# A change to a kernel

A Trainium2 kernel in Tile. Each change is traced through the code before it is run; then its result is given, and at the end why.

## The inputs

From the reference program:

~~~python
D_MODEL = 1024
BATCH = 1
SEQ = 512
DEPTH = 2
CTX_LEN = 256
GRID_W = 64
N_EVEN = (DEPTH + 1) // 2
N_ODD = DEPTH // 2
EPS = 1e-6
RET_HEADS = 4
RET_HEAD_DIM = D_MODEL // 8
RET_W = RET_HEADS * RET_HEAD_DIM
RET_CHUNK = 128
ROPE_BASE = 10000.0
ROPE_PAIRS = (RET_HEAD_DIM // 8, 3 * RET_HEAD_DIM // 16, 3 * RET_HEAD_DIM // 16)
CONV_CH = D_MODEL // 2
CONV_K = 31
EVEN_IN = 4 * RET_W + 2 * CONV_CH
EVEN_MIX = RET_W + CONV_CH
POOL_CH = D_MODEL // 2
POOL_WINDOWS = (2, 4, 8, 16)
POOL_GROUPS = len(POOL_WINDOWS)
POOL_GC = POOL_CH // POOL_GROUPS
SG_CH = D_MODEL // 2
SG_GROUPS = 4
SG_GC = SG_CH // SG_GROUPS
SG_CHUNK = 128
ODD_IN = POOL_CH + 2 * SG_CH
ODD_MIX = POOL_CH + SG_CH
D_FF = ((8 * D_MODEL // 3 + 255) // 256) * 256
kernel_name = 'hybrid_retention_conformer_pool_gmlp_prefix_dit'
_first_inputs = setup_inputs
_narrow_inputs = setup_inputs
~~~

The reference program's inputs, by name, type and shape:

~~~text
x: float32 [1, 512, 1024]
c: float32 [1, 1024]
ctx: float32 [1, 256, 1024]
c_ctx: float32 [1024]
ada_w: float32 [2, 1024, 6144]
ada_b: float32 [2, 6144]
norm_w: float32 [2, 2, 1024]
even_w_in: float32 [1, 1024, 3072]
even_w_out: float32 [1, 1024, 1024]
ret_decay_logit: float32 [1, 2, 4]
conv_dw_w: float32 [1, 31, 512]
conv_ln_w: float32 [1, 512]
conv_ln_b: float32 [1, 512]
odd_w_in: float32 [1, 1024, 1536]
odd_w_out: float32 [1, 1024, 1024]
pool_w: float32 [1, 4, 128, 128]
pool_scale: float32 [1, 512]
sg_ln_w: float32 [1, 512]
sg_ln_b: float32 [1, 512]
sg_w: float32 [1, 4, 128, 128]
sg_b: float32 [1, 4, 128]
ffn_w_gate: float32 [2, 1024, 2816]
ffn_w_up: float32 [2, 1024, 2816]
ffn_w_down: float32 [2, 2816, 1024]
final_norm_w: float32 [1024]
~~~

## The kernel

This version passes the check below. Parts that the changes do not touch are left out, as marked.

~~~python
from contextlib import ExitStack
import numpy as np
import concourse.bass as bass
import concourse.tile as tile
from concourse import mybir
from concourse._compat import with_exitstack
F32 = mybir.dt.float32
F32R = mybir.dt.float32r
BF16 = mybir.dt.bfloat16
AF = mybir.ActivationFunctionType
ALU = mybir.AluOpType
AX = mybir.AxisListType
P = 128
D = 1024
KD = 8
T = 512
C = 256
DEPTH = 2
NH = 4
CONV_K = 31
DFF = 2816
EPS = 1e-6
WINDOWS = (2, 4, 8, 16)
GRID_W = 64
HALVES = (slice(0, 256), slice(256, 512))
PAIRS = (16, 24, 24)
URGENT = 3000
AHEAD = 1500
EVEN_RATE = 0.2
ADA_RATE = 0.25
# ... lines 31 to 38 stand in the diff
V_NORM = 96
V_FIN = 128
V_CLW = 136
V_CLB = 140
V_PSC = 144
V_CW = 148
V_N = 272
K_ID = 0
K_EDGE = 128
K_LW = 154
K_N = 160
def edge_cols():
    cols = []
    for w in WINDOWS:
# ... lines 53 to 55 left out
        lo = np.clip(t - left, 0, T - 1)
        hi = np.clip(t + right, 0, T - 1)
# ... lines 58 to 60 left out
def shape_constants():
# ... lines 62 to 71 left out
    for lt in range(2):
# ... lines 73 to 84 left out
    ac = angles(np.arange(C), z, z)
    a = ax.T
    rope = [np.concatenate([np.cos(a), np.cos(a)], 0), np.concatenate([-np.sin(a), np.sin(a)], 0)]
    for f in (np.concatenate([np.cos(ac), np.cos(ac)], 1), np.concatenate([-np.sin(ac), np.sin(ac)], 1)):
        rope += [f[:P], f[P:]]
    rope.append(np.broadcast_to(np.arange(T), (P, T)))
    rope = np.ascontiguousarray(np.concatenate(rope, 1).astype(np.float32))
    return k, lin, rope
@with_exitstack
def trunk_kernel(ctx: ExitStack, tc: tile.TileContext, A, out: bass.AP):
    nc = tc.nc
    const = ctx.enter_context(tc.tile_pool(name="const", bufs=1))
# ... lines 97 to 103 stand in the diff
    def nm(s):
        cnt[0] += 1
        return f"{s}{cnt[0]}"
    def slot(dt=F32, cols=T):
        return act.tile([P, cols], dt, name=nm("a"), tag="act")
    def bank(kind="g"):
        pool = psum.get(kind, psum["g"])
        return pool.tile([P, 512], F32, name=nm("p" + kind), tag="p")
    def psum_pool(name, bufs):
        return tc.tile_pool(name=name, bufs=bufs, space=bass.MemoryType.PSUM)
    def sm(cols, tag, dt=F32):
        return small.tile([P, cols], dt, name=nm("s"), tag=tag)
    latest = [None]
    def noted(op):
        def f(**kw):
            latest[0] = op(**kw).ins
        return f
    TT = noted(nc.vector.tensor_tensor)
    TS = noted(nc.vector.tensor_scalar)
    STT = noted(nc.vector.scalar_tensor_tensor)
    ACT = nc.scalar.activation
# ... lines 125 to 133 stand in the diff
    ones = const.tile([P, P], F32, name="ones")
# ... lines 135 to 146 stand in the diff
    def place(piece):
        at = latest[0]
        if pace["place"]:
            with tc.issue_after(at):
                piece()
        else:
            piece()
        latest[0] = at
    def tick(us):
        if filler:
            pace["due"] += us * pace["rate"]
            while filler and pace["due"] >= filler[0][0]:
                cost, piece = filler.pop(0)
# ... lines 160 to 163 left out
    def drain(keep=0):
        while len(filler) > keep:
            place(filler.pop(0)[1])
    def split_w(raw, cols):
        hi = whl.tile([P, 1024], F32R, name=nm("wh"), tag="wh")
        lo = whl.tile([P, 1024], F32R, name=nm("wl"), tag="wl")
        ACT(out=hi[:, :cols], in_=raw, func=AF.Copy)
        nc.vector.tensor_tensor(out=lo[:, :cols], in0=raw, in1=hi[:, :cols].bitcast(F32), op=ALU.subtract)
        return hi, lo
    def load_w(w, k0, kn, c0, cn):
        per = 1024 // cn
        res = []
        with tc.high_priority(offset=AHEAD):
            for a in range(0, kn, per):
                n = min(kn - a, per)
                raw = wraw.tile([P, 1024], F32, name=nm("raw"), tag="raw")
                r0 = (k0 + a) * P
                nc.sync.dma_start(out=raw[:, :n * cn].rearrange("p (k c) -> p k c", c=cn),
                                  in_=w[r0:r0 + n * P, c0:c0 + cn].rearrange("(k p) c -> p k c", p=P))
                hi, lo = split_w(raw[:, :n * cn], n * cn)
# ... lines 184 to 189 stand in the diff
        with tc.high_priority(offset=AHEAD):
            for a, tag in ((0, "wh"), (2, "wl")):
                raw = whl.tile([P, 1024], F32, name=nm("wf"), tag=tag)
                r0 = (k0 + a) * P
                nc.sync.dma_start(out=raw.rearrange("p (k c) -> p k c", c=512),
                                  in_=w[r0:r0 + 2 * P, c0:c0 + 512].rearrange("(k p) c -> p k c", p=P))
                res += [raw[:, :512], raw[:, 512:]]
        return res
    def mm1(ps, L, R, first, last):
        nc.tensor.matmul(ps, L, R, start=first, stop=last)
        tick(4 * R.shape[1] / 2400)
    def out_proj(w, k0, rhs, gate, parts):
        W = [load_raw(w, k0, c0) for c0 in (0, 512)]
        for c in parts:
            for d in range(KD):
                s = slice((d % 4) * P, (d % 4 + 1) * P)
                ps = bank()[:, :c.stop - c.start]
                for k in range(4):
                    mm1(ps, W[d // 4][k][:, s], rhs[k][:, c], k == 0, k == 3)
                STT(out=xT[d][:, c], in0=ps, scalar=gate[:, d:d + 1], in1=xT[d][:, c], op0=ALU.mult, op1=ALU.add)
    def split(src, cols=T, hi_eng="act"):
        hi = slot(F32R)
        lo = slot(F32R)
        if hi_eng == "act":
            ACT(out=hi[:, :cols], in_=src, func=AF.Copy)
        else:
            nc.vector.tensor_copy(out=hi[:, :cols], in_=src)
        TT(out=lo[:, :cols], in0=src, in1=hi[:, :cols].bitcast(F32), op=ALU.subtract)
        return hi[:, :cols], lo[:, :cols]
    def mm3(ps, L, R, first, last):
        (lh, ll), (rh, rl) = L, R
        nc.tensor.matmul(ps, lh, rl, start=first, stop=False)
        nc.tensor.matmul(ps, lh, rh, start=False, stop=False)
        nc.tensor.matmul(ps, ll, rh, start=False, stop=last)
        tick(3 * rh.shape[1] / 2400)
    def gemm(w, kn, c0, ntile, rhs, evac, k0=0):
        cn = ntile * P
        per = 1024 // cn
        ps = [bank() for _ in range(ntile)]
# ... lines 229 to 239 left out
        W = load_w(w, 0, KD, c0, 512)
# ... lines 241 to 251 left out
    def gemm_last(w, k0, rhs, gate):
        W = [load_w(w, k0, 4, c0, 512) for c0 in (0, 512)]
        for c in HALVES:
            for d in range(KD):
                s = slice((d % 4) * P, (d % 4 + 1) * P)
                ps = bank()
                for k in range(4):
                    hi, lo = W[d // 4][k]
                    mm3(ps[:, :256], (hi[:, s], lo[:, s]), (rhs[k][0][:, c], rhs[k][1][:, c]), k == 0, k == 3)
                STT(out=xT[d][:, c], in0=ps[:, :256], scalar=gate[:, d:d + 1], in1=xT[d][:, c],
                    op0=ALU.mult, op1=ALU.add)
    def gemm_acc(w, k0, kn, rhs, gate):
        for half in range(2):
            def ev(i, ps):
# ... lines 266 to 301 stand in the diff
        res = []
        for k in range(KD):
            t = tiles[k] if in_place else slot()
            TT(out=t[:, :n], in0=tiles[k], in1=pb, op=ALU.mult)
            res.append(t[:, :n])
        return res
    def modulated(t, acol, scol, dst=None):
        n = t.shape[1]
        ACT(out=t, in_=t, func=AF.Identity, scale=acol, bias=scol)
        if dst is None and n == T:
            return split(t, n)
        if dst is None:
            both = slot(F32R)
            dst = both[:, :n], both[:, n:2 * n]
        ACT(out=dst[0], in_=t, func=AF.Copy)
        TT(out=dst[1], in0=t, in1=dst[0].bitcast(F32), op=ALU.subtract)
        return dst
# ... lines 319 to 329 left out
        o = V_NORM + (2 * l + i) * 8
        STT(out=a, in0=scale, scalar=1.0, in1=vec[:, o:o + 8], op0=ALU.add, op1=ALU.mult)
        return a
    mods = {}
    araw = [None]
    def row_dot(raw, row, dst, last=True):
        STT(out=raw if last else dump, in0=raw, scalar=1.0, in1=row, op0=ALU.mult, op1=ALU.mult, accum_out=dst)
    def ada(l, m):
        acc = const.tile([P, KD], F32, name=nm("acc"))
        md = const.tile([P, KD], F32, name=nm("mod"))
# ... lines 340 to 346 stand in the diff
                if d == KD - 1:
                    o = V_ADAB + 48 * l + 8 * m
                    TT(out=md, in0=acc, in1=vec[:, o:o + 8], op=ALU.add)
            return f
        return [(1.2, piece(d)) for d in range(KD)]
    def even_start(pool):
        w_in = A["even_w_in"]
# ... lines 354 to 360 stand in the diff
            return raws
        crow = []
        for i in range(2):
# ... lines 364 to 415 stand in the diff
            ACT(out=t, in_=ps[4 + i], func=AF.Sigmoid)
# ... lines 417 to 439 stand in the diff
        for i in range(4):
            u = dpool.tile([P, PW], F32, name=f"u{i}")
            nc.vector.memset(u[:, :W2], 0.0)
# ... lines 443 to 448 stand in the diff
                    cv[i] = slot()
                wcol = cwc[:, i * CONV_K + j:i * CONV_K + j + 1]
                src = up[i][:, j:j + T]
                if j == 0:
                    ACT(out=cv[i], in_=src, func=AF.Copy, scale=wcol)
# ... lines 454 to 493 stand in the diff
            nc.sync.dma_start(out=rope_x[i], in_=A["rope"][:, i * T:(i + 1) * T])
        nc.sync.dma_start(out=rope_c, in_=A["rope"][:, 2 * T:2 * T + 2 * C])
        trow = slot()
        nc.sync.dma_start(out=trow, in_=A["rope"][:, 2 * T + 2 * C:])
        lin = dpool.tile([P, 896], F32, name="lin")
        nc.sync.dma_start(out=lin, in_=A["lin"])
        def rope(ps, n, cosT, sinT):
            a = slot()
            b = slot()
            ACT(out=b[0:64, :n], in_=ps[64:128, :n], func=AF.Copy)
            ACT(out=b[64:128, :n], in_=ps[0:64, :n], func=AF.Copy)
            TT(out=a[:, :n], in0=ps[:, :n], in1=cosT, op=ALU.mult)
# ... lines 506 to 511 stand in the diff
            s = slice(i * P, (i + 1) * P)
            ps = bank()
# ... lines 514 to 519 stand in the diff
            ps = bank()
            for k in range(KD):
                mm3(ps, (hc[k][0][:, s], hc[k][1][:, s]), W[k], k == 0, k == KD - 1)
            a = slot()
            b = slot()
            pv, av, bv = (t.rearrange("p (h f e) -> p h f e", h=NH, f=2) for t in (ps, a, b))
            for f in range(2):
                ACT(out=bv[:, :, f, :], in_=pv[:, :, 1 - f, :], func=AF.Copy)
            for t, src, o in ((a, ps, 0), (b, b, 2 * P)):
                tab = rope_c[:, o + j * P:o + (j + 1) * P].unsqueeze(1).broadcast_to([P, NH, P])
                TT(out=t.rearrange("p (h e) -> p h e", h=NH), in0=src.rearrange("p (h e) -> p h e", h=NH),
# ... lines 531 to 546 stand in the diff
            ps = bank()
            for k in range(KD):
                mm3(ps, (hc[k][0][:, s], hc[k][1][:, s]), W[k], k == 0, k == KD - 1)
            vd = [slot() for _ in range(2)]
            for d in range(2):
                for h in range(NH):
                    hs = slice(h * P, (h + 1) * P)
                    ACT(out=vd[d][:, hs], in_=ps[:, hs], func=AF.Copy, scale=lw[:, j, d, h:h + 1])
            vc.append(vd)
        scl = float(P) ** -0.5
        S = []
        for g in range(2):
            ps = bank()
            for h in range(2 * g, 2 * g + 2):
                hs = slice(h * P, (h + 1) * P)
                for d in range(2):
                    o = (h % 2) * 256 + d * P
                    for j in range(2):
                        nc.tensor.matmul(ps[:, o:o + P], kc[j][:, hs], vc[j][d][:, hs], start=(j == 0), stop=(j == 1))
# ... lines 566 to 581 stand in the diff
            TS(out=t2[:, mid], in0=lin[:, mid], scalar1=1.0, scalar2=nlg[:, 4 + h:5 + h], op0=ALU.add, op1=ALU.mult)
            STT(out=t2[:, mid], in0=lin[:, mid], scalar=lg[:, h:h + 1], in1=t2[:, mid], op0=ALU.mult, op1=ALU.min)
            ACT(out=t2[:, mid], in_=t2[:, mid], func=AF.Exp)
# ... lines 585 to 650 stand in the diff
        a = scale_vec(mods[(1, 1)], 1, 0)
        hx, second = norm_mod_x(a, mods[(1, 0)])
        bcr = [slot() for _ in range(3)]
        for i in range(3):
            nc.scalar.dma_start(out=bcr[i], in_=A["rows"][i:i + 1, :].partition_broadcast(P))
        sgw = slot()
        nc.scalar.dma_start(out=sgw, in_=A["sg_wT"])
        plw = slot()
        nc.scalar.dma_start(out=plw.rearrange("p (g d) -> p g d", g=4),
                            in_=A["pool_w"].rearrange("g c d -> c g d"))
# ... lines 661 to 766 left out
    with tc.tile_pool(name="start", bufs=1) as pool, psum_pool("psS", 8) as psum["g"]:
        even = even_start(pool)
    with psum_pool("psEg", 4) as psum["g"], psum_pool("psEm", 4) as psum["m"]:
        with tc.tile_pool(name="even", bufs=1) as pool:
# ... lines 771 to 773 left out
    with tc.tile_pool(name="ada", bufs=1) as pool:
        araw[0] = pool
# ... lines 776 to 781 left out
        drain()
    with tc.tile_pool(name="odd", bufs=1) as pool:
# ... lines 784 to 786 left out
        with tc.high_priority(offset=URGENT):
# ... lines 788 to 801 left out
    def cols(v):
        return v.reshape(-1, P).T
    vec = np.concatenate([
        cols(f["ada_b"]), cols(f["norm_w"]), cols(f["final_norm_w"]), cols(f["conv_ln_w"][0]),
        cols(f["conv_ln_b"][0]), cols(f["pool_scale"][0]),
        f["conv_dw_w"][0].T.reshape(4, P, CONV_K).transpose(1, 0, 2).reshape(P, 4 * CONV_K),
    ], 1)
    kst, lin, rope = shape_constants()
# ... lines 810 to 829 left out
    A = {n: nc.dram_tensor(f"in_{n}", a.shape, F32, kind="ExternalInput").ap() for n, a in arrays.items()}
# ... lines 831 to 835 left out
~~~

## The check

Each version is built for the chip and then run in the instruction-level simulator with its race detector on. The run must end, and the outputs must be finite and agree with the reference within bounds. A version can fail by a data race, a semaphore race, a deadlock, NaN or inf, wrong values, a read of memory that it has not written, or a refusal by the build. The simulator fills memory that was never written with NaN and refuses most reads of bytes that still belong to an earlier tile. Tile gives a tile its slot at its first write; tiles of one tag take their slots in the order in which the code first writes them, while other ready work may be reordered; a deadlock over slots is found when the kernel is built.

## Change 1, to the kernel above

~~~diff
--- before.py
+++ after.py
@@ -31,8 +31,23 @@
 PLACE_EVEN = False
 PLACE_FFN = True
 START_BUFS = 6
-LAG = 3
-OWN = 3
+ACT_SLOTS = 46
+WARM0 = 1
+WARM1 = 0
+WARM2 = 0
+HOLD = 3
+AR_BUFS = 3
+R_ENG = 'act'
+PE_TAPS = 12
+LATE = 9
+CUTS = (1, 8, 12)
+ADAS = (2, 1, 1, 2)
+FIRST0 = 28
+PE_EVERY = 1
+TAKES = (1, 1, 1, 1, 2)
+DEEP = 2
+KEEP = 36
+ADA_AT = 3
 BANKS_G = 6
 PIECES = (8, 6, 4, 4)
 V_ADAB = 0
@@ -97,7 +112,7 @@
     xres = ctx.enter_context(tc.tile_pool(name="xres", bufs=1))
     wraw = ctx.enter_context(tc.tile_pool(name="wraw", bufs=4))
     whl = ctx.enter_context(tc.tile_pool(name="whl", bufs=5))
-    act = ctx.enter_context(tc.tile_pool(name="act", bufs=45))
+    act = ctx.enter_context(tc.tile_pool(name="act", bufs=ACT_SLOTS))
     small = ctx.enter_context(tc.tile_pool(name="small", bufs=4))
     psum = {}
     cnt = [0]
@@ -125,9 +140,7 @@
     GTS = nc.gpsimd.tensor_scalar
     GTT = nc.gpsimd.tensor_tensor
     vec = const.tile([P, V_N], F32, name="vec")
-    nc.scalar.dma_start(out=vec, in_=A["vec"])
     kst = const.tile([P, K_N], F32, name="kst")
-    nc.scalar.dma_start(out=kst, in_=A["kst"])
     lgz = const.tile([P, 8], F32, name="lgz")
     nc.scalar.dma_start(out=lgz, in_=A["ret_decay_logit"].partition_broadcast(P))
     ident = kst[:, K_ID:K_ID + P]
@@ -135,12 +148,17 @@
     nc.vector.memset(ones, 1.0)
     mhalf = const.tile([P, 4], F32, name="mhalf")
     nc.vector.memset(mhalf, -0.5)
+    eps = const.tile([P, 1], F32, name="eps")
+    nc.vector.memset(eps, EPS)
+    first = const.tile([P, 4], F32, name="first")
+    ACT(out=first, in_=mhalf, func=AF.Silu)
     dump = const.tile([P, D], BF16, name="dump")
     xT = []
     for k in range(KD):
         x = xres.tile([P, T], F32, name=f"x{k}")
         nc.sync.dma_start(out=x, in_=A["xT"][k * P:(k + 1) * P, :])
         xT.append(x)
+    nc.sync.dma_start(out=kst, in_=A["kst"])
     cbx = const.tile([P, D], F32, name="cbx")
     filler = []
     pace = {"rate": 0.0, "due": 0.0, "place": PLACE_EVEN}
@@ -184,6 +202,16 @@
                 for k in range(n):
                     s = slice(k * cn, (k + 1) * cn)
                     res.append((hi[:, s], lo[:, s]))
+        return res
+    def load_slots(w, k0, c0):
+        res = []
+        with tc.high_priority(offset=AHEAD):
+            for a in range(0, KD, 2):
+                raw = wraw.tile([P, 1024], F32, name=nm("raw"), tag="raw")
+                r0 = (k0 + a) * P
+                nc.sync.dma_start(out=raw.rearrange("p (k c) -> p k c", c=512),
+                                  in_=w[r0:r0 + 2 * P, c0:c0 + 512].rearrange("(k p) c -> p k c", p=P))
+                res += [split(raw[:, :512]), split(raw[:, 512:])]
         return res
     def load_raw(w, k0, c0):
         res = []
@@ -266,36 +294,44 @@
                 d = half * 4 + i
                 STT(out=xT[d], in0=ps, scalar=gate[:, d:d + 1], in1=xT[d], op0=ALU.mult, op1=ALU.add)
             gemm(w, kn, half * 512, 4, rhs, ev, k0=k0)
-    def rstd_bcast(ss, mean_scale, diag=None):
+    def rstd_diag(ss, mean_scale, eng="dve"):
         n = ss.shape[1]
         nt = n // P
         p4 = bank("m")
         for j in range(nt):
             nc.tensor.matmul(p4[:, j:j + 1], ss[:, j * P:(j + 1) * P], ones[:, 0:1], start=True, stop=True)
-        v = sm(4, "v")
-        TS(out=v[:, :nt], in0=p4[:, :nt], scalar1=mean_scale, scalar2=EPS, op0=ALU.mult, op1=ALU.add)
+        v = sm(4, "v")[:, :nt]
+        if eng == "act":
+            ACT(out=v, in_=p4[:, :nt], func=AF.Identity, scale=mean_scale, bias=eps)
+        else:
+            TS(out=v, in0=p4[:, :nt], scalar1=mean_scale, scalar2=EPS, op0=ALU.mult, op1=ALU.add)
         r = sm(4, "r")
-        nc.gpsimd.tensor_tensor(out=r[:, :nt], in0=v[:, :nt], in1=mhalf[:, :nt], op=ALU.pow)
+        nc.gpsimd.tensor_tensor(out=r[:, :nt], in0=v, in1=mhalf[:, :nt], op=ALU.pow)
         dg = slot()
         for j in range(nt):
             dj = dg[:, j * P:(j + 1) * P]
-            if diag != "act":
+            if eng == "act":
+                ACT(out=dj, in_=ident, func=AF.Copy, scale=r[:, j:j + 1])
+            else:
                 TS(out=dj, in0=ident, scalar1=r[:, j:j + 1], scalar2=None, op0=ALU.mult)
-            else:
-                ACT(out=dj, in_=ident, func=AF.Copy, scale=r[:, j:j + 1])
-        pb = bank("m")
-        nc.tensor.matmul(pb[:, :n], ones, dg[:, :n], start=True, stop=True)
-        return pb[:, :n]
+        return dg[:, :n]
+    def spread(dg, kind="m"):
+        pb = bank(kind)[:, :dg.shape[1]]
+        nc.tensor.matmul(pb, ones, dg, start=True, stop=True)
+        return pb
+    def rstd_bcast(ss, mean_scale, eng="dve"):
+        return spread(rstd_diag(ss, mean_scale, eng))
     def sumsq(tiles):
         n = tiles[0].shape[1]
-        ss = None
+        sums = []
         for t in tiles:
-            q = slot()
-            ACT(out=q[:, :n], in_=t, func=AF.Square)
-            if ss is not None:
-                TT(out=q[:, :n], in0=ss[:, :n], in1=q[:, :n], op=ALU.add)
-            ss = q
-        return ss[:, :n]
+            q = slot()[:, :n]
+            ACT(out=q, in_=t, func=AF.Square)
+            if len(sums) == 2:
+                TT(out=q, in0=sums.pop(0), in1=q, op=ALU.add)
+            sums.append(q)
+        TT(out=sums[1], in0=sums[0], in1=sums[1], op=ALU.add)
+        return sums[1]
     def normed(tiles, in_place=False):
         n = tiles[0].shape[1]
         pb = rstd_bcast(sumsq(tiles), 1.0 / D)
@@ -340,7 +376,7 @@
         mods[(l, m)] = md
         def piece(d):
             def f():
-                raw = araw[0].tile([P, D], F32, name=nm("ar"), tag="ar", bufs=2)
+                raw = araw[0].tile([P, D], F32, name=nm("ar"), tag="ar", bufs=AR_BUFS)
                 r0 = m * D + d * P
                 nc.sync.dma_start(out=raw, in_=A["ada_wT"][l, r0:r0 + P, :])
                 row_dot(raw, cbx, acc[:, d:d + 1])
@@ -354,7 +390,10 @@
         def load_ada(k):
             raws = []
             for m in range(2):
-                raw = pool.tile([P, D], F32, name=nm("ar"), tag="ar", bufs=START_BUFS)
+                if k < HOLD:
+                    raw = pool.tile([P, D], F32, name=nm("ar"), tag="ar", bufs=START_BUFS)
+                else:
+                    raw = whl.tile([P, D], F32, name=nm("ar"), tag=("wh", "wl")[m])
                 r0 = m * D + k * P
                 nc.sync.dma_start(out=raw, in_=A["ada_wT"][0, r0:r0 + P, :])
                 raws.append(raw)
@@ -364,52 +403,121 @@
             cr = pool.tile([P, D], F32, name=nm("ar"), tag="ar", bufs=START_BUFS)
             nc.gpsimd.dma_start(out=cr[0:1, :], in_=A["c2"][i:i + 1, :])
             crow.append(cr)
-        raws = [load_ada(0)]
-        ssx = sumsq(xT)
+        raws = []
+        wrs = []
+        def load_wr(k):
+            wr = wraw.tile([P, D], F32, name=nm("raw"), tag="raw")
+            nc.sync.dma_start(out=wr, in_=w_in[k * P:(k + 1) * P, 2048:3072])
+            wrs.append(wr)
+        cacc = const.tile([P, 2, KD], F32, name="cacc")
+        acol = const.tile([P, KD], F32, name="acol")
+        xacc = const.tile([P, 2, KD], F32, name="xacc")
+        adab = vec[:, V_ADAB:V_ADAB + 16].rearrange("p (m d) -> p m d", m=2)
         cbc = pool.tile([P, D], F32, name="cbc")
-        for i, cb in enumerate((cbx, cbc)):
+        hx = []
+        last_act = None
+        def warm(n, rhs):
+            ps = bank()
+            for _ in range(n):
+                nc.tensor.matmul(ps[:, :256], ones, rhs[:, :256], start=True, stop=True)
+        def c_rows(i, cb):
             for j in range(2):
                 s = slice(j * T, (j + 1) * T)
                 ps = bank()
                 nc.tensor.matmul(ps, ones[0:1, :], crow[i][0:1, s], start=True, stop=True)
-                ACT(out=cb[:, s], in_=ps, func=AF.Silu)
-        pb = rstd_bcast(ssx, 1.0 / D, "dve")
-        cacc = const.tile([P, 2, KD], F32, name="cacc")
-        acol = const.tile([P, KD], F32, name="acol")
-        xacc = const.tile([P, 2, KD], F32, name="xacc")
-        adab = vec[:, V_ADAB:V_ADAB + 16].rearrange("p (m d) -> p m d", m=2)
+                yield lambda s=s, ps=ps: ACT(out=cb[:, s], in_=ps, func=AF.Silu)
+        def dots(k, m):
+            row_dot(raws[k][m], cbx, xacc[:, m, k:k + 1], last=False)
+        def cols(k):
+            TT(out=xacc[:, :, k:k + 1], in0=xacc[:, :, k:k + 1], in1=adab[:, :, k:k + 1], op=ALU.add)
+            STT(out=acol[:, k:k + 1], in0=xacc[:, 1, k:k + 1], scalar=1.0, in1=vec[:, V_NORM + k:V_NORM + k + 1],
+                op0=ALU.add, op1=ALU.mult)
+        def hi_of(src):
+            hi = slot(F32R)
+            nonlocal last_act
+            last_act = ACT(out=hi, in_=src, func=AF.Copy).ins
+            return hi
+        def lo_of(src, hi):
+            lo = slot(F32R)
+            TT(out=lo, in0=src, in1=hi.bitcast(F32), op=ALU.subtract)
+            return lo
         def ctx_dots(k):
             for m in range(2):
                 row_dot(raws[k][m], cbc, cacc[:, m, k:k + 1])
-        hx = []
-        ps = [bank() for _ in range(8)]
-        for k in range(KD):
-            wr = wraw.tile([P, D], F32, name=nm("raw"), tag="raw")
-            nc.sync.dma_start(out=wr, in_=w_in[k * P:(k + 1) * P, 2048:3072])
-            if k:
-                raws.append(load_ada(k))
-            for m in range(2):
-                row_dot(raws[k][m], cbx, xacc[:, m, k:k + 1], last=False)
-            TT(out=xacc[:, :, k:k + 1], in0=xacc[:, :, k:k + 1], in1=adab[:, :, k:k + 1], op=ALU.add)
-            STT(out=acol[:, k:k + 1], in0=xacc[:, 1, k:k + 1], scalar=1.0, in1=vec[:, V_NORM + k:V_NORM + k + 1],
-                op0=ALU.add, op1=ALU.mult)
-            t = slot()
-            TT(out=t, in0=xT[k], in1=pb, op=ALU.mult)
-            hx.append(modulated(t, acol[:, k:k + 1], xacc[:, 0, k:k + 1]))
-            if k < OWN:
-                hi, lo = split_w(wr, D)
-                W = [(hi[:, :T], lo[:, :T]), (hi[:, T:], lo[:, T:])]
-            else:
-                W = [split(wr[:, :T]), split(wr[:, T:])]
-            for i in (4, 5, 6, 7, 0, 1, 2, 3):
-                hi, lo = W[i // 4]
-                s = slice((i % 4) * P, (i % 4 + 1) * P)
-                mm3(ps[i], (hi[:, s], lo[:, s]), hx[k], k == 0, k == KD - 1)
-            if k >= LAG:
-                ctx_dots(k - LAG)
-        for k in range(KD - LAG, KD):
-            ctx_dots(k)
-        TT(out=cacc, in0=cacc, in1=adab, op=ALU.add)
+        raws.append(load_ada(0))
+        nc.sync.dma_start(out=vec, in_=A["vec"])
+        load_wr(0)
+        with tc.manual_schedule(engines={mybir.EngineType.DVE, mybir.EngineType.Activation, mybir.EngineType.PE}):
+            sums = []
+            for k in range(KD):
+                q = slot()
+                ACT(out=q, in_=xT[k], func=AF.Square)
+                warm(WARM0, xT[k])
+                if len(sums) == 2:
+                    TT(out=q, in0=sums.pop(0), in1=q, op=ALU.add)
+                sums.append(q)
+                if k == 4:
+                    rows = list(c_rows(0, cbx))
+            for f in rows:
+                f()
+            TT(out=sums[1], in0=sums[0], in1=sums[1], op=ALU.add)
+            p4 = bank()
+            for j in range(4):
+                nc.tensor.matmul(p4[:, j:j + 1], sums[1][:, j * P:(j + 1) * P], ones[:, 0:1], start=True, stop=True)
+            dots(0, 0)
+            v = sm(4, "v")
+            TS(out=v, in0=p4[:, :4], scalar1=1.0 / D, scalar2=EPS, op0=ALU.mult, op1=ALU.add)
+            r = sm(4, "r")
+            nc.gpsimd.tensor_tensor(out=r, in0=v, in1=mhalf, op=ALU.pow)
+            rows = list(c_rows(1, cbc))
+            warm(WARM1, xT[0])
+            dots(0, 1)
+            dg = slot()
+            for j in range(4):
+                dj = dg[:, j * P:(j + 1) * P]
+                if j % 2:
+                    ACT(out=dj, in_=ident, func=AF.Copy, scale=r[:, j:j + 1])
+                else:
+                    TS(out=dj, in0=ident, scalar1=r[:, j:j + 1], scalar2=None, op0=ALU.mult)
+            pb = bank()
+            nc.tensor.matmul(pb, ones, dg, start=True, stop=True)
+            warm(WARM2, xT[0])
+            cols(0)
+            rb = slot()
+            ps = [bank() for _ in range(8)]
+            for k in range(KD):
+                wh = [hi_of(wrs[k][:, :T]), hi_of(wrs[k][:, T:])]
+                if k:
+                    dots(k, 1)
+                    cols(k)
+                else:
+                    W = [(wh[0], lo_of(wrs[k][:, :T], wh[0]))]
+                t = slot()
+                TT(out=t, in0=xT[k], in1=rb if k else pb, op=ALU.mult)
+                ACT(out=t, in_=t, func=AF.Identity, scale=acol[:, k:k + 1], bias=xacc[:, 0, k:k + 1])
+                th = hi_of(t)
+                if k:
+                    W = [(wh[0], lo_of(wrs[k][:, :T], wh[0]))]
+                else:
+                    ACT(out=rb, in_=pb, func=AF.Copy)
+                W.append((wh[1], lo_of(wrs[k][:, T:], wh[1])))
+                if k < KD - 1:
+                    raws.append(load_ada(k + 1))
+                    load_wr(k + 1)
+                    if k:
+                        dots(k + 1, 0)
+                hx.append((th, lo_of(t, th)))
+                if k == 0:
+                    dots(1, 0)
+                for i in (4, 5, 6, 7, 0, 1, 2, 3):
+                    hi, lo = W[i // 4]
+                    s = slice((i % 4) * P, (i % 4 + 1) * P)
+                    mm3(ps[i], (hi[:, s], lo[:, s]), hx[k], k == 0, k == KD - 1)
+                if k == 0:
+                    for f in rows:
+                        f()
+            held = latest[0]
+            held_act = last_act
         us = []
         for i in range(4):
             t = slot()
@@ -417,23 +525,19 @@
             us.append(t)
         for i in range(4):
             TT(out=us[i], in0=ps[i], in1=us[i], op=ALU.mult)
-        return hx, us, cacc
-    def even_layer(dpool, hx, us, cacc):
+        def ctx_cols():
+            with tc.issue_after(held):
+                for k in range(KD):
+                    ctx_dots(k)
+            TT(out=cacc, in0=cacc, in1=adab, op=ALU.add)
+            return cacc
+        return hx, us, ctx_cols, held, held_act
+    def even_layer(dpool, hx, us, ctx_cols, held, held_act):
         araw[0] = dpool
         w_in = A["even_w_in"]
         w_out = A["even_w_out"]
         W2 = CONV_K // 2
         PW = T + 2 * W2
-        cT = []
-        for k in range(0, KD, 2):
-            c = slot()
-            nc.sync.dma_start(out=c.rearrange("p (k t) -> p k t", k=2),
-                              in_=A["ctxT"][k * P:(k + 2) * P, :].rearrange("(k p) t -> p k t", p=P))
-            cT += [c[:, :C], c[:, C:]]
-        ac = const.tile([P, KD], F32, name="ac")
-        STT(out=ac, in0=cacc[:, 1, :], scalar=1.0, in1=vec[:, V_NORM:V_NORM + 8], op0=ALU.add, op1=ALU.mult)
-        tcx = normed(cT, True)
-        hc = [modulated(tcx[k], ac[:, k:k + 1], cacc[:, 0, k:k + 1]) for k in range(KD)]
         cwc = vec[:, V_CW:V_CW + 4 * CONV_K]
         cv = [None] * 4
         up = []
@@ -443,6 +547,33 @@
             nc.vector.memset(u[:, W2 + T:], 0.0)
             ACT(out=u[:, W2:W2 + T], in_=us[i], func=AF.Copy)
             up.append(u)
+        if PE_TAPS:
+            cwh = const.tile([P, CONV_K], F32R, name="cwh")
+            ACT(out=cwh, in_=cwc[:, :CONV_K], func=AF.Copy)
+            cwl = const.tile([P, CONV_K], F32, name="cwl")
+            TT(out=cwl, in0=cwc[:, :CONV_K], in1=cwh.bitcast(F32), op=ALU.subtract)
+            uh, ul = (dpool.tile([P, 896], F32R, name=n, tag="dm", bufs=2)[:, :PW] for n in ("uh", "ul"))
+            ACT(out=uh, in_=up[0], func=AF.Copy)
+            TT(out=ul, in0=up[0], in1=uh.bitcast(F32), op=ALU.subtract)
+            pcv = bank("m")
+        pe_left = list(range(0, PE_TAPS, 2))
+        def pe_taps(n):
+            for _ in range(min(n, len(pe_left))):
+                j0 = pe_left.pop(0)
+                js = range(j0, min(PE_TAPS, j0 + 2))
+                dg = slot(F32R)
+                for n, j in enumerate(js):
+                    for o, col in ((0, cwh.bitcast(F32)), (P, cwl)):
+                        ACT(out=dg[:, 2 * P * n + o:2 * P * n + o + P], in_=ident, func=AF.Copy, scale=col[:, j:j + 1])
+                for n, j in enumerate(js):
+                    d = slice(2 * P * n, 2 * P * n + P), slice(2 * P * n + P, 2 * P * n + 2 * P)
+                    first, last = j == 0, j == PE_TAPS - 1
+                    nc.tensor.matmul(pcv, dg[:, d[0]], ul[:, j:j + T], start=first, stop=False)
+                    nc.tensor.matmul(pcv, dg[:, d[0]], uh[:, j:j + T], start=False, stop=False)
+                    nc.tensor.matmul(pcv, dg[:, d[1]], uh[:, j:j + T], start=False, stop=last)
+            if n and PE_TAPS and not pe_left and cv[0] is None:
+                cv[0] = slot()
+                ACT(out=cv[0], in_=pcv, func=AF.Copy)
         def tap(i, j):
             def f():
                 if j == 0:
@@ -454,40 +585,40 @@
                 else:
                     STT(out=cv[i], in0=src, scalar=wcol, in1=cv[i], op0=ALU.mult, op1=ALU.add)
             return f
-        filler.extend((0.6, tap(i, j)) for j in range(CONV_K) for i in range(4))
-        filler.extend(ada(0, 2))
-        pace["rate"] = EVEN_RATE
-        lg = const.tile([P, 8], F32, name="lg")
-        z1 = sm(8, "z1")
-        TS(out=z1, in0=lgz, scalar1=-1.0, scalar2=None, op0=ALU.mult)
-        TT(out=z1, in0=z1, in1=lgz, op=ALU.min)
-        e = sm(8, "z2")
-        ACT(out=e, in_=z1, func=AF.Exp)
-        d2 = sm(8, "z3")
-        GTS(out=d2, in0=e, scalar1=2.0, scalar2=None, op0=ALU.add)
-        nc.vector.reciprocal(out=d2, in_=d2)
-        sv = sm(8, "z4")
-        GTT(out=sv, in0=e, in1=d2, op=ALU.mult)
-        s2 = sm(8, "z5")
-        GTT(out=s2, in0=sv, in1=sv, op=ALU.mult)
-        pl = sm(8, "z6")
-        GTS(out=pl, in0=s2, scalar1=2.0 / 17, scalar2=2.0 / 15, op0=ALU.mult, op1=ALU.add)
-        for n in (13, 11, 9, 7, 5, 3, 1):
-            GTT(out=pl, in0=pl, in1=s2, op=ALU.mult)
-            GTS(out=pl, in0=pl, scalar1=2.0 / n, scalar2=None, op0=ALU.add)
-        GTT(out=pl, in0=pl, in1=sv, op=ALU.mult)
-        STT(out=lg, in0=lgz, scalar=0.0, in1=pl, op0=ALU.min, op1=ALU.subtract)
-        nlg = const.tile([P, 8], F32, name="nlg")
-        GTS(out=nlg, in0=lg, scalar1=-1.0, scalar2=None, op0=ALU.mult)
-        lw = const.tile([P, 2, 2, 4], F32, name="lw")
-        for lt in range(2):
-            for d in range(2):
-                k0 = K_LW + 2 * lt + d
-                GTS(out=lw[:, lt, d, :], in0=lg[:, 4 * d:4 * d + 4], scalar1=kst[:, k0:k0 + 1], scalar2=None,
-                   op0=ALU.mult)
-        ACT(out=lw, in_=lw, func=AF.Exp)
-        xb = const.tile([P, 4], F32, name="xb")
-        GTS(out=xb, in0=lg[:, 4:8], scalar1=float(T - 1), scalar2=None, op0=ALU.mult)
+        with tc.issue_after(held), tc.issue_after(held_act):
+            lg = const.tile([P, 8], F32, name="lg")
+            z1 = sm(8, "z1")
+            TS(out=z1, in0=lgz, scalar1=-1.0, scalar2=None, op0=ALU.mult)
+            TT(out=z1, in0=z1, in1=lgz, op=ALU.min)
+            z0 = sm(8, "z0")
+            TS(out=z0, in0=lgz, scalar1=0.0, scalar2=None, op0=ALU.min)
+            e = sm(8, "z2")
+            ACT(out=e, in_=z1, func=AF.Exp)
+            d2 = sm(8, "z3")
+            GTS(out=d2, in0=e, scalar1=2.0, scalar2=None, op0=ALU.add)
+            nc.vector.reciprocal(out=d2, in_=d2)
+            sv = sm(8, "z4")
+            GTT(out=sv, in0=e, in1=d2, op=ALU.mult)
+            s2 = sm(8, "z5")
+            GTT(out=s2, in0=sv, in1=sv, op=ALU.mult)
+            pl = sm(8, "z6")
+            GTS(out=pl, in0=s2, scalar1=-2.0 / 17, scalar2=-2.0 / 15, op0=ALU.mult, op1=ALU.add)
+            for n in (13, 11, 9, 7, 5, 3, 1):
+                GTT(out=pl, in0=pl, in1=s2, op=ALU.mult)
+                GTS(out=pl, in0=pl, scalar1=-2.0 / n, scalar2=None, op0=ALU.add)
+            GTT(out=pl, in0=pl, in1=sv, op=ALU.mult)
+            GTT(out=lg, in0=z0, in1=pl, op=ALU.add)
+            nlg = const.tile([P, 8], F32, name="nlg")
+            GTS(out=nlg, in0=lg, scalar1=-1.0, scalar2=None, op0=ALU.mult)
+            lw = const.tile([P, 2, 2, 4], F32, name="lw")
+            for lt in range(2):
+                for d in range(2):
+                    k0 = K_LW + 2 * lt + d
+                    GTS(out=lw[:, lt, d, :], in0=lg[:, 4 * d:4 * d + 4], scalar1=kst[:, k0:k0 + 1], scalar2=None,
+                       op0=ALU.mult)
+            ACT(out=lw, in_=lw, func=AF.Exp)
+            xb = const.tile([P, 4], F32, name="xb")
+            GTS(out=xb, in0=lg[:, 4:8], scalar1=float(T - 1), scalar2=None, op0=ALU.mult)
         rope_x = [slot() for _ in range(2)]
         rope_c = slot()
         for i in range(2):
@@ -506,6 +637,43 @@
             TT(out=b[:, :n], in0=b[:, :n], in1=sinT, op=ALU.mult)
             TT(out=a[:, :n], in0=a[:, :n], in1=b[:, :n], op=ALU.add)
             return a
+        Q = []
+        def ev_q(i, ps):
+            Q.append(rope(ps, T, rope_x[0], rope_x[1]))
+            pe_taps(PE_EVERY)
+        W = load_slots(w_in, 0, 0)
+        for i in range(NH):
+            s = slice(i * P, (i + 1) * P)
+            ps = bank()
+            for k in range(KD):
+                mm3(ps, (W[k][0][:, s], W[k][1][:, s]), hx[k], k == 0, k == KD - 1)
+            ev_q(i, ps)
+        cT = []
+        for k in range(0, KD, 2):
+            c = slot()
+            nc.sync.dma_start(out=c.rearrange("p (k t) -> p k t", k=2),
+                              in_=A["ctxT"][k * P:(k + 2) * P, :].rearrange("(k p) t -> p k t", p=P))
+            cT += [c[:, :C], c[:, C:]]
+        cacc = ctx_cols()
+        taps = [(0.6, tap(i, j)) for j in range(CONV_K) for i in range(1, 4)]
+        late = [(0.6, tap(0, j)) for j in range(PE_TAPS, CONV_K)]
+        for n, piece in enumerate(late):
+            taps.insert(FIRST0 + n * 4, piece)
+        for n, piece in enumerate(ada(0, 2)):
+            taps.insert(20 + n * (ADA_AT + 1), piece)
+        filler.extend(taps)
+        pace["rate"] = EVEN_RATE
+        sg = []
+        def ev_g(i, ps):
+            t = slot()
+            ACT(out=t, in_=ps, func=AF.Silu)
+            sg.append(t)
+            pe_taps(PE_EVERY)
+        gemm(w_in, KD, 1536, 4, hx, ev_g)
+        ac = const.tile([P, KD], F32, name="ac")
+        STT(out=ac, in0=cacc[:, 1, :], scalar=1.0, in1=vec[:, V_NORM:V_NORM + 8], op0=ALU.add, op1=ALU.mult)
+        tcx = normed(cT, True)
+        hc = [modulated(tcx[k], ac[:, k:k + 1], cacc[:, 0, k:k + 1]) for k in range(KD)]
         W = load_w(w_in, 0, KD, 512, 512)
         kx = []
         for i in range(NH):
@@ -514,6 +682,7 @@
             for k in range(KD):
                 mm3(ps, (W[k][0][:, s], W[k][1][:, s]), hx[k], k == 0, k == KD - 1)
             kx.append(rope(ps, T, rope_x[0], rope_x[1]))
+            pe_taps(PE_EVERY)
         kc = []
         for j in range(2):
             s = slice(j * P, (j + 1) * P)
@@ -531,16 +700,9 @@
                    in1=tab, op=ALU.mult)
             TT(out=a, in0=a, in1=b, op=ALU.add)
             kc.append(a)
+            pe_taps(PE_EVERY)
+        pe_taps(16)
         W = load_w(w_in, 0, KD, 1024, 512)
-        vt = []
-        for j in range(4):
-            s = slice(j * P, (j + 1) * P)
-            ps = bank()
-            for k in range(KD):
-                mm3(ps, (hx[k][0][:, s], hx[k][1][:, s]), W[k], k == 0, k == KD - 1)
-            v = slot()
-            ACT(out=v, in_=ps, func=AF.Copy)
-            vt.append(v)
         vc = []
         for j in range(2):
             s = slice(j * P, (j + 1) * P)
@@ -566,16 +728,6 @@
             t = slot()
             ACT(out=t, in_=ps, func=AF.Copy, scale=scl)
             S += [t[:, :256], t[:, 256:]]
-        Q = []
-        def ev_q(i, ps):
-            Q.append(rope(ps, T, rope_x[0], rope_x[1]))
-        W = load_w(w_in, 0, KD, 0, 512)
-        for i in range(NH):
-            s = slice(i * P, (i + 1) * P)
-            ps = bank()
-            for k in range(KD):
-                mm3(ps, (W[k][0][:, s], W[k][1][:, s]), hx[k], k == 0, k == KD - 1)
-            ev_q(i, ps)
         def decay(h):
             t2 = dpool.tile([P, 896], F32, name=nm("dm"), tag="dm", bufs=2)
             mid = slice(384, 512)
@@ -585,66 +737,162 @@
             ACT(out=t2[:, 512:], in_=lin[:, 512:], func=AF.Exp, scale=lg[:, h:h + 1])
             ACT(out=t2[:, :384], in_=lin[:, :384], func=AF.Exp, scale=nlg[:, 4 + h:5 + h], bias=nlg[:, 4 + h:5 + h])
             return t2
+        def inter_exp(h, d):
+            x = slot()
+            if d == 0:
+                ACT(out=x, in_=trow, func=AF.Exp, scale=lg[:, h:h + 1], bias=lg[:, h:h + 1])
+            else:
+                ACT(out=x, in_=trow, func=AF.Exp, scale=nlg[:, 4 + h:5 + h], bias=xb[:, h:h + 1])
+            return [x]
+        def inter_mul(h, xi):
+            for x in xi:
+                TT(out=x, in0=x, in1=Q[h], op=ALU.mult)
+        dx = [decay(0), decay(1)]
+        xi = [inter_exp(0, 0) + inter_exp(0, 1)]
+        inter_mul(0, xi[0])
+        vt = []
+        for j in range(4):
+            s = slice(j * P, (j + 1) * P)
+            ps = bank()
+            for k in range(KD):
+                mm3(ps, (hx[k][0][:, s], hx[k][1][:, s]), W[k], k == 0, k == KD - 1)
+            v = slot()
+            ACT(out=v, in_=ps, func=AF.Copy)
+            vt.append(v)
         def conv_norm():
             pmn = bank("m")
             for i in range(4):
                 nc.tensor.matmul(pmn, ones, cv[i], start=(i == 0), stop=(i == 3))
+            yield
             xc = []
             for i in range(4):
                 t = slot()
                 STT(out=t, in0=pmn, scalar=-1.0 / 512, in1=cv[i], op0=ALU.mult, op1=ALU.add)
                 xc.append(t)
-            pb = rstd_bcast(sumsq(xc), 1.0 / 512)
+            ss = sumsq(xc)
+            yield
+            dg = yield from rstd_steps(ss, 1.0 / 512, "m")
+            yield
+            pb = spread(dg)
+            yield
+            conv_cat.extend(slot() for _ in range(4))
+            for c in HALVES:
+                for i in range(4):
+                    TT(out=xc[i][:, c], in0=xc[i][:, c], in1=pb[:, c], op=ALU.mult)
+                    ACT(out=conv_cat[i][:, c], in_=xc[i][:, c], func=AF.Silu, scale=vec[:, V_CLW + i:V_CLW + i + 1],
+                        bias=vec[:, V_CLB + i:V_CLB + i + 1])
+            yield
+        def score(n):
+            h, j = divmod(n, 4)
+            psc = bank("m")
+            nc.tensor.matmul(psc, kx[h][:, j * P:(j + 1) * P], Q[h], start=True, stop=True)
+            return psc
+        def take(n):
+            for _ in range(min(n, len(filler))):
+                filler.pop(0)[1]()
+        def ret_norm(h, y, y2):
+            kind = "g" if h + 1 < NH else "m"
+            dg = yield from rstd_steps(y2, 1.0 / P, kind)
+            yield
+            pb = spread(dg, kind)
+            yield
+            TT(out=y, in0=y, in1=pb, op=ALU.mult)
+            TT(out=y, in0=y, in1=sg[h], op=ALU.mult)
+            yield
+        def rstd_steps(ss, mean_scale, kind):
+            p4 = bank(kind)
+            for j in range(4):
+                nc.tensor.matmul(p4[:, j:j + 1], ss[:, j * P:(j + 1) * P], ones[:, 0:1], start=True, stop=True)
+            v = sm(4, "v")
+            ACT(out=v, in_=p4[:, :4], func=AF.Identity, scale=mean_scale, bias=eps)
+            r = sm(4, "r")
+            nc.gpsimd.tensor_tensor(out=r, in0=v, in1=mhalf, op=ALU.pow)
+            yield
+            dg = slot()
+            for j in range(4):
+                ACT(out=dg[:, j * P:(j + 1) * P], in_=ident, func=AF.Copy, scale=r[:, j:j + 1])
+            return dg
+        ret_cat = []
+        pe_taps(16)
+        drain(KEEP)
+        with tc.manual_schedule(engines={mybir.EngineType.DVE, mybir.EngineType.Activation, mybir.EngineType.PE}):
+            sc = [score(n) for n in range(DEEP)]
+            norm = iter(())
+            for h in range(NH):
+                hs = slice(h * P, (h + 1) * P)
+                py = bank("g")
+                for j in range(4):
+                    m = slot()
+                    STT(out=m, in0=sc.pop(0), scalar=scl, in1=dx[h][:, 384 - P * j:384 - P * j + T],
+                        op0=ALU.mult, op1=ALU.mult)
+                    if 4 * h + j + DEEP < 4 * NH:
+                        sc.append(score(4 * h + j + DEEP))
+                    nc.tensor.matmul(py, vt[j][:, hs], m, start=(j == 0), stop=False)
+                    if h + 1 < NH:
+                        if j == 0:
+                            xi.append(inter_exp(h + 1, 0))
+                        elif j == 1:
+                            xi[h + 1] += inter_exp(h + 1, 1)
+                        elif j == 2:
+                            inter_mul(h + 1, xi[h + 1])
+                    take(TAKES[j])
+                    next(norm, None)
+                for d in range(2):
+                    nc.tensor.matmul(py, S[h][:, d * P:(d + 1) * P], xi[h][d], start=False, stop=(d == 1))
+                y = slot()
+                ACT(out=y, in_=py, func=AF.Copy)
+                y2 = slot()
+                ACT(out=y2, in_=y, func=AF.Square)
+                if h + 2 < NH:
+                    dx.append(decay(h + 2))
+                take(TAKES[4])
+                norm = ret_norm(h, y, y2)
+                ret_cat.append(y)
+            def put(d, ps):
+                STT(out=xT[d], in0=ps, scalar=mods[(0, 2)][:, d:d + 1], in1=xT[d], op0=ALU.mult, op1=ALU.add)
             conv_cat = []
-            for i in range(4):
-                TT(out=xc[i], in0=xc[i], in1=pb, op=ALU.mult)
-                t = slot()
-                ACT(out=t, in_=xc[i], func=AF.Silu, scale=vec[:, V_CLW + i:V_CLW + i + 1],
-                    bias=vec[:, V_CLB + i:V_CLB + i + 1])
-                conv_cat.append(t)
-            return conv_cat
-        ret = []
-        for h in range(NH):
-            dx = decay(h)
-            hs = slice(h * P, (h + 1) * P)
-            py = bank("m")
-            for j in range(4):
-                psc = bank("m")
-                nc.tensor.matmul(psc, kx[h][:, j * P:(j + 1) * P], Q[h], start=True, stop=True)
-                m = slot()
-                STT(out=m, in0=psc, scalar=scl, in1=dx[:, 384 - P * j:384 - P * j + T], op0=ALU.mult, op1=ALU.mult)
-                nc.tensor.matmul(py, vt[j][:, hs], m, start=(j == 0), stop=False)
-            for d in range(2):
-                xi = slot()
-                if d == 0:
-                    ACT(out=xi, in_=trow, func=AF.Exp, scale=lg[:, h:h + 1], bias=lg[:, h:h + 1])
-                else:
-                    ACT(out=xi, in_=trow, func=AF.Exp, scale=nlg[:, 4 + h:5 + h], bias=xb[:, h:h + 1])
-                TT(out=xi, in0=xi, in1=Q[h], op=ALU.mult)
-                nc.tensor.matmul(py, S[h][:, d * P:(d + 1) * P], xi, start=False, stop=(d == 1))
-            y = slot()
-            ACT(out=y, in_=py, func=AF.Copy)
-            y2 = slot()
-            ACT(out=y2, in_=y, func=AF.Square)
-            pb = rstd_bcast(y2, 1.0 / P)
-            TT(out=y, in0=y, in1=pb, op=ALU.mult)
-            ret.append(y)
-        sg = []
-        def ev_g(i, ps):
-            t = slot()
-            ACT(out=t, in_=ps, func=AF.Silu)
-            sg.append(t)
-        gemm(w_in, KD, 1536, 4, hx, ev_g)
-        ret_cat = []
-        for h in range(NH):
-            TT(out=ret[h], in0=ret[h], in1=sg[h], op=ALU.mult)
-            ret_cat.append(ret[h])
-        drain()
-        conv_cat = conv_norm()
-        filler.extend(ada(0, 3) + ada(0, 4))
+            W = [load_raw(w_out, 0, c0) for c0 in (0, 512)]
+            ps = [bank() for _ in range(4)]
+            for k in range(4):
+                for i in range(4):
+                    mm1(ps[i], W[0][k][:, i * P:(i + 1) * P], ret_cat[k], k == 0, k == 3)
+                if k == 0:
+                    next(norm)
+                    take(LATE)
+                    next(norm)
+                elif k == 1:
+                    list(norm)
+            take(len(filler))
+            held = latest[0]
+            for d in range(4):
+                put(d, ps[d])
+            ACT(out=first, in_=mhalf, func=AF.Silu)
+            chain = conv_norm()
+            filler.extend(ada(0, 3) + ada(0, 4))
+            for n in range(16):
+                if n in CUTS:
+                    next(chain)
+                d, k = divmod(n, 4)
+                if k == 0:
+                    pd = bank()
+                mm1(pd, W[1][k][:, d * P:(d + 1) * P], ret_cat[k], k == 0, k == 3)
+                if n == CUTS[0]:
+                    take(ADAS[0])
+                    next(chain)
+                    take(ADAS[1])
+                elif n == CUTS[1]:
+                    take(ADAS[2])
+                    next(chain)
+                elif n == CUTS[2]:
+                    next(chain)
+                    take(ADAS[3])
+                if k == 3:
+                    put(4 + d, pd)
+            list(chain)
+            held = latest[0]
         pace["rate"] = 0.5
-        out_proj(w_out, 0, ret_cat, mods[(0, 2)], (slice(0, T),))
-        drain()
+        with tc.issue_after(held):
+            drain()
         out_proj(w_out, 4, conv_cat, mods[(0, 2)], HALVES)
     def odd_layer(dpool):
         w_in = A["odd_w_in"]
~~~

### Trace

1. The hunks, in order.
 - Constants: `ACT_SLOTS = 46`, `HOLD`, `PE_TAPS = 12`, `KEEP = 36`, `CUTS`, and others.
 - Pools and loads: `act` goes from 45 to 46 slots; the `vec` and `kst` DMAs move to sync; `eps` and `first` are new const tiles; `load_slots` splits weights into `act` slots.
 - Norm: `rstd_bcast` becomes `rstd_diag` plus `spread`; `sumsq` keeps two running sums; the ada tag `ar` gets 3 buffers.
 - `even_start`: ada rows for k >= 3 go to `wh`/`wl`; a `manual_schedule` block replaces the loop; `ctx_dots` moves into the returned `ctx_cols`.
 - `even_layer`: 12 conv taps on the PE, the gate math re-signed, Q and gate GEMMs moved early, vt moved late, retention and the first half of the output projection put in a second manual block.

2. Moved loads. `vec` is first written by `nc.sync.dma_start(out=vec, in_=A["vec"])`, before `cols(0)` reads `adab`. `kst` is written after the x loads, and `ident` is first read by the `dg` diagonal. `ACT(out=first, in_=mhalf...)` follows the memset of `mhalf`. Writers precede readers in code, and Tile adds the waits.

3. Sums. In the first block k=0 and k=1 give [q0,q1]; k=2 adds q0 into q2, giving [q1,q2]; k=7 gives [q6,q7]; the last TT adds both. All eight squares are counted once. `p4` gets four `start=True` matmuls in one bank, on different columns. The Trainium skill's PSUM page says such a start clears bits and not data, so the earlier columns survive; none of them accumulates.

4. PSUM in `even_start`: 8 banks. Can `ps` starve? `rows = list(c_rows(1, cbc))` fills two banks, and their Silu copies are emitted only after the k=0 matmuls. `pb` is freed by `ACT(out=rb, in_=pb...)`. The PE therefore gets 6 banks, for i = 4,5,6,7,0,1, and waits at i = 2. ACT's own order at k=0 is wh, t, th, rb, then the two Silus. None of these reads a `ps` bank, so ACT reaches `f()` and frees both banks. This holds if the manual order is kept engine by engine; a single order over all three engines would stop here.

5. Dots. `dots(0,0)`, `dots(0,1)` and `cols(0)` precede the loop. k=0 emits `dots(1,0)` at its end; k=1 emits `dots(1,1)`, `cols(1)`, `dots(2,0)`; k=6 emits `dots(7,0)`. Each `raws[k+1]` is appended before its first dot. `adab` is added once per column.

6. Tag `ar` in the start pool has 6 slots: two `crow`, then raws 0, 1 and 2. Raws 2 take the `crow` slots, which the `c_rows` matmuls free. Raws 3 to 7 take five `wh` and five `wl`, exactly `bufs=5`. The next `whl` writer is the gate GEMM's `load_w`, coded after `cacc = ctx_cols()`. `load_slots` avoids `whl`, so the Q stage does not wait on it.

7. Lifetime. `ctx_cols` reads `cbc` and raws 0 to 2, allocated from the `start` pool, after `even = even_start(pool)` and the end of that `with`. Do the `even` tiles `u0..u3` overwrite them? Their writes are coded before `ctx_dots`. Releases are made after tracing, and each depends on all accessors of its tile, so a reused range should wait for the late dots. Those dots need no `even` tile, no PSUM and no `act` slot, only `held`, so there is no cycle. How a closed pool treats a later access is not printed; this stays the main risk.

8. PE taps. `pe_left` is 0,2,4,6,8,10. Each trip writes 4×128 columns of `dg`, filling 512, and slices at 0, 128, 256, 384 match. Reads of `uh` reach 11+512 = 523 of 542. `start` is at j=0 and `last` at j=11, in a bank of its own. The inner `n` is rebound to 1, so the closing `if n` stays true. Four pairs run in Q and two in `ev_g`, so `cv[0]` exists at the second `ev_g`. The first late tap is inserted at index 28 and then pushed back by ada pieces; the gate GEMM pays about 20.5 µs × 0.2 = 4.1 µs, near 7 taps. No tap meets `None`.

9. `act` peaks.
 - Q: hx 16 + W 16 + ropes and trow 4 + Q 3 + a, b 2 + dg 1 = 42.
 - kx: hx 16 + hc 8 + Q 4 + sg 4 + cv 4 + 4 tables + kx 3 + a, b 2 = 45.
 - kc: 42 + 1 + 2 = 45.
 - vc: 43 + 2 = 45 for j=0. For j=1 a count of 47 appears, but hc's last reads are that trip's matmuls, which precede the `vd` writes, so 8 slots come free. It fits 46.

10. Space in `even`, in bytes: const about 9,800, xres 16,384, wraw 16,384, whl 40,960, act 94,208, small about 1,500; even pool 8,704 + 3,584 + 7,168 + 12,288 = 31,744. The sum is near 211,000 of about 208 KiB (the SBUF page). It fits narrowly. The odd pool's tiles are left out.

11. Gate math. `pl` has every coefficient negated, and `lg = z0 + pl` replaces `min(x,0) - pl`; the two are equal. GpSimd operands are all SBUF.

12. Retention. Scores use `m`, at most two ahead of four banks. `py` and the norms of heads 0 to 2 use `g`: at most three. `ret_norm` needs four `next` calls to finish its two TTs, and each following head makes four. Head 3's norm is ended by `list(norm)` at k=1, before `ret_cat[3]` is read at k=3. `dx` has two `dm` slots; `decay(2)` waits for head 0's STTs, which are earlier on DVE.

13. Filler: 93 + 19 + 8 = 120, drained to 36. Takes are 24, then 9, then `take(len(filler))`, so all conv taps and `mods[(0, 2)]` are complete before `put` and `conv_norm`.

14. `conv_norm` yields six times; the three cuts call `next` six times in all, and `list(chain)` ends it. `conv_cat` is bound before the first `next`. `pd` waits for a `put` earlier on DVE. That closes the chain.

15. Weighing: no certain fault is found in the printed lines. The riskiest access is `ctx_dots` reading start-pool tiles late, closed by releases depending on every accessor; next is the bank wait at k=0, closed by ACT's order. A pass is the likelier outcome, with a build refusal or stale data from that late read as the main alternatives.

Verdict before the run: it passes the check (chance of passing: 71 in 100).

### Result

The version passed the check.

## Why change 1 passed

A near version deadlocked:

~~~text
DeadlockException: Deadlock detected!
Tile wh508_2460 (needed by I-2462, InstActivation from kernel.py::184) is waiting for a slot of tag 'wh' of pool 'whl' (bufs=5); all of that tag's slots are held by wf373_2024, wf375_2028, wf428_2225, wf430_2229, wh505_2454.
Tile raw557_2808 (needed by I-2809, InstDMACopy from kernel.py::195) is waiting for a slot of tag 'raw' of pool 'wraw' (bufs=4); all of that tag's slots are held by raw507_2458, raw510_2464, raw513_2470, raw553_2775.
Tile pg385_2055 (needed by I-2056, InstMatmult from kernel.py::316) is waiting for a slot of tag 'p' of pool 'psEg' (bufs=4); all of that tag's slots are held by pg380_2041, pg381_2042, pg382_2043, pg383_2044.
[cut]
~~~

From that version to this one (the hunks that bear on the fault; 7 others are left out):

~~~diff
--- before.py
+++ after.py
@@ -780,12 +792,14 @@
                 filler.pop(0)[1]()
         def ret_norm(h, y, y2):
-            dg = yield from rstd_steps(y2, 1.0 / P)
-            pb = spread(dg, "g")
+            kind = "g" if h + 1 < NH else "m"
+            dg = yield from rstd_steps(y2, 1.0 / P, kind)
+            yield
+            pb = spread(dg, kind)
             yield
             TT(out=y, in0=y, in1=pb, op=ALU.mult)
             TT(out=y, in0=y, in1=sg[h], op=ALU.mult)
             yield
-        def rstd_steps(ss, mean_scale):
-            p4 = bank("g")
+        def rstd_steps(ss, mean_scale, kind):
+            p4 = bank(kind)
             for j in range(4):
                 nc.tensor.matmul(p4[:, j:j + 1], ss[:, j * P:(j + 1) * P], ones[:, 0:1], start=True, stop=True)
@@ -835,28 +849,49 @@
                 norm = ret_norm(h, y, y2)
                 ret_cat.append(y)
+            def put(d, ps):
+                STT(out=xT[d], in0=ps, scalar=mods[(0, 2)][:, d:d + 1], in1=xT[d], op0=ALU.mult, op1=ALU.add)
+            conv_cat = []
             W = [load_raw(w_out, 0, c0) for c0 in (0, 512)]
-            next(norm)
             ps = [bank() for _ in range(4)]
             for k in range(4):
-                if k == 3:
-                    list(norm)
                 for i in range(4):
                     mm1(ps[i], W[0][k][:, i * P:(i + 1) * P], ret_cat[k], k == 0, k == 3)
-                if k in (0, 1):
+                if k == 0:
                     next(norm)
-        def put(d, ps):
-            STT(out=xT[d], in0=ps, scalar=mods[(0, 2)][:, d:d + 1], in1=xT[d], op0=ALU.mult, op1=ALU.add)
-        for d in range(4):
-            put(d, ps[d])
-        drain()
-        conv_cat = conv_norm()
-        filler.extend(ada(0, 3) + ada(0, 4))
+                    take(LATE)
+                    next(norm)
+                elif k == 1:
+                    list(norm)
+            take(len(filler))
+            held = latest[0]
+            for d in range(4):
+                put(d, ps[d])
+            ACT(out=first, in_=mhalf, func=AF.Silu)
+            chain = conv_norm()
+            filler.extend(ada(0, 3) + ada(0, 4))
+            for n in range(16):
+                if n in CUTS:
+                    next(chain)
+                d, k = divmod(n, 4)
+                if k == 0:
+                    pd = bank()
+                mm1(pd, W[1][k][:, d * P:(d + 1) * P], ret_cat[k], k == 0, k == 3)
+                if n == CUTS[0]:
+                    take(ADAS[0])
+                    next(chain)
+                    take(ADAS[1])
+                elif n == CUTS[1]:
+                    take(ADAS[2])
+                    next(chain)
+                elif n == CUTS[2]:
+                    next(chain)
+                    take(ADAS[3])
+                if k == 3:
+                    put(4 + d, pd)
+            list(chain)
+            held = latest[0]
         pace["rate"] = 0.5
-        for d in range(4, 8):
-            ps = bank()
-            for k in range(4):
-                mm1(ps, W[1][k][:, (d - 4) * P:(d - 3) * P], ret_cat[k], k == 0, k == 3)
-            put(d, ps)
-        drain()
+        with tc.issue_after(held):
+            drain()
         out_proj(w_out, 4, conv_cat, mods[(0, 2)], HALVES)
     def odd_layer(dpool):
~~~

The tightest place is where head 3's norm overlaps the output projection. `ps = [bank() for _ in range(4)]` takes all four banks of `psEg` (`bufs=4`). Each stays held until its `put`, and `put` needs the k=3 matmuls, which read `ret_cat[3]`, the `y` that head 3's norm is still scaling. That norm must therefore need no `g` bank. The line that ensures this is `kind = "g" if h + 1 < NH else "m"`: head 3's `p4` and `pb` go to `psEm`, whose score banks are already consumed.

The near version called `spread(dg, "g")` for every head. Its `next(norm)` after the k=0 matmuls asked for `pg385` while `pg380` to `pg383`, the four `ps` tiles, held every slot. `pb` waits for `ps`, `ps` for `put`, `put` for `y`, and `y` for `pb`: a cycle on any schedule. The message's `wh` line follows from it: `wf373` and `wf375` are `W` tiles of that unfinished projection, and the later weight loads queue behind them (likely, as the list is cut).

The deciding rule, that a tile waits until a slot of its tag is free, is shown by the message; the cycle itself comes from the code.

On a chip. No chip run of this version is shown, and a pass in the simulator leaves that open.

The trace in hindsight. The forecast was right. Step 12 came nearest to deciding it: "`py` and the norms of heads 0 to 2 use `g`: at most three" has the right split, and `list(norm)` at k=1 does end head 3's norm before the k=3 reads. It never counted the four `ps` banks against that norm, so the real risk was only half closed. Step 15 named other places, those of steps 7 and 4, as riskiest. The pass settles the late start-pool read and the bank wait at k=0 for the simulator. Step 6 rests on the left-out body of `gemm`, step 8 on the left-out end of `tick`, and step 7 on unprinted pool behaviour.

To carry over. When a change interleaves a norm with a projection that holds every bank of one PSUM tag, check that no tile needed to produce that projection's last operand, and first written after the projection's tiles have taken those banks, comes from the same tag.
